# A change to a kernel

A Trainium2 kernel in raw Bass. Each change is traced through the code before it is run; then its result is given, and at the end why.

## The inputs

From the reference program:

~~~python
D_MODEL = 1024
BATCH = 1
SEQ = 256
DEPTH = 1
CHUNK = 64
Q_BLOCK = 128
EPS = 1e-6
D_ATTN = D_MODEL // 2
HEAD_DIM = 64
N_HEADS = D_ATTN // HEAD_DIM
N_IDX_HEADS = 4
IDX_DIM = 64
TOPK_MAX = 256
D_POOL = D_MODEL // 2
POOL_WINDOWS = (2, 4, 8, 16)
N_POOL_GROUPS = len(POOL_WINDOWS)
POOL_GROUP_DIM = D_POOL // N_POOL_GROUPS
N_BRANCH = 2
N_EXPERTS = 32
TOP_K_EXPERTS = 4
D_EXPERT = D_MODEL
SWIGLU_LIMIT = 7.0
SWIGLU_ALPHA = 1.702
_WIDTHS = (D_ATTN, D_ATTN, D_ATTN, N_IDX_HEADS * IDX_DIM, IDX_DIM, N_IDX_HEADS, D_POOL, N_BRANCH * D_MODEL)
D_IN_PROJ = sum(_WIDTHS)
SPLIT_OFFSETS = tuple(int(v) for v in np.cumsum(_WIDTHS)[:-1])
kernel_name = "hybrid_dsa_pool_moe_block"
_drawn_inputs = setup_inputs
def setup_inputs(seed: int = 0) -> dict:
    key = jax.random.key(seed)
    ks = jax.random.split(key, 20)
    f32 = jnp.float32
    nrm = lambda k, shape, s: jax.random.normal(k, shape, f32) * s
    return {
        "x": nrm(ks[0], (BATCH, SEQ, D_MODEL), 1.0),
        "attn_norm_g": 1.0 + nrm(ks[1], (DEPTH, D_MODEL), 0.05),
        "w_in": nrm(ks[2], (DEPTH, D_MODEL, D_IN_PROJ), D_MODEL ** -0.5),
        "q_norm_g": 1.0 + nrm(ks[3], (DEPTH, HEAD_DIM), 0.05),
        "k_norm_g": 1.0 + nrm(ks[4], (DEPTH, HEAD_DIM), 0.05),
        "pool_w": nrm(ks[5], (DEPTH, N_POOL_GROUPS, POOL_GROUP_DIM, POOL_GROUP_DIM), POOL_GROUP_DIM ** -0.5),
        "pool_b": nrm(ks[6], (DEPTH, D_POOL), 0.02),
        "pool_scale": 1.0 + nrm(ks[7], (DEPTH, D_POOL), 0.05),
        "w_branch_attn": nrm(ks[8], (DEPTH, D_ATTN, D_MODEL), D_ATTN ** -0.5),
        "w_branch_pool": nrm(ks[9], (DEPTH, D_POOL, D_MODEL), D_POOL ** -0.5),
        "w_out": nrm(ks[10], (DEPTH, D_MODEL, D_MODEL), D_MODEL ** -0.5),
        "ffn_norm_g": 1.0 + nrm(ks[11], (DEPTH, D_MODEL), 0.05),
        "router_w": nrm(ks[12], (DEPTH, D_MODEL, N_EXPERTS), D_MODEL ** -0.5),
        "router_b": nrm(ks[13], (DEPTH, N_EXPERTS), 0.01),
        "expert_w1": nrm(ks[14], (DEPTH, N_EXPERTS, D_MODEL, 2 * D_EXPERT), D_MODEL ** -0.5),
        "expert_b1": nrm(ks[15], (DEPTH, N_EXPERTS, 2 * D_EXPERT), 0.02),
        "expert_w2": nrm(ks[16], (DEPTH, N_EXPERTS, D_EXPERT, D_MODEL), D_EXPERT ** -0.5),
        "expert_b2": nrm(ks[17], (DEPTH, N_EXPERTS, D_MODEL), 0.02),
    }
def setup_inputs(seed=0):
    import zlib
    import numpy as np
    out = dict(_drawn_inputs(seed))
    spreads = {}
    factors = {'q_norm_g': 4.13, 'k_norm_g': 3.072, 'expert_b1': 5.503, 'expert_b2': 6.362}
    for name, (base, spread) in spreads.items():
        noise = np.random.default_rng([zlib.crc32(name.encode()), seed]).standard_normal(out[name].shape)
        drawn = base * np.exp(spread * noise) if base else spread * noise
        out[name] = __import__('jax').numpy.asarray(drawn.astype(out[name].dtype))
    for name, factor in factors.items():
        out[name] = (out[name] * factor).astype(out[name].dtype)
    return out
~~~

## The kernel

This version passes the check below. Parts that the changes do not touch are left out, as marked.

~~~python
from contextlib import ExitStack
import concourse.bass as bass
from concourse import mybir
F32 = mybir.dt.float32
I32 = mybir.dt.int32
ALU = mybir.AluOpType
ACT = mybir.ActivationFunctionType
AX_X = mybir.AxisListType.X
P = 128
BANK = 512
EPS = 1e-6
CHUNK = 64
# ... lines 13 to 22 left out
def block_kernel(nc, x, attn_norm_g, w_in, q_norm_g, k_norm_g, pool_w, pool_b, pool_scale,
                 w_branch_attn, w_branch_pool, w_out, ffn_norm_g, router_w, router_b,
                 expert_w1, expert_b1, expert_w2, expert_b2, out):
    _, T, D = x.shape
# ... lines 27 to 31 left out
    FE = expert_w2.shape[2]
# ... lines 33 to 54 left out
    CHUNK_N = 4096
    W1_ROWS, W2_ROWS = CHUNK_N // (2 * FE), CHUNK_N // D
    W1_CHUNKS, W2_CHUNKS = KD // W1_ROWS, KD // W2_ROWS
# ... lines 58 to 64 left out
    with ExitStack() as ctx:
# ... lines 66 to 109 left out
        g2_rows = work[0:KD // W1_ROWS, 4, 0:W1_ROWS * P]
# ... lines 111 to 113 left out
        bias_pick = sb("bias_pick", [P, SLOTS])
# ... lines 115 to 118 left out
        before = sb("before", [P, P])
# ... lines 120 to 166 left out
        chunk_used, half_used = sem("chunk_used"), sem("half_used")
        first_gathered, first_hT = sem("first_gathered"), sem("first_hT")
        names = """gain_in idx_late consts inv_ok ident_ok vec_row_ok vec_ps vec_ok x_ss x_rms x_inv inv_diag inv_ps inv_row xT_ps hT_dve hT_act
# ... lines 170 to 174 left out
            most_ok result_dve result_act stored bias_ok""".split()
        s = {n: sem(n) for n in names}
        dve_step, act_step, pool_step = sem("dve_step"), sem("act_step"), sem("pool_step")
        pick_ok, gathered, hTe_ok, gemm1, gate_ok, sig_ok, glu_ok = (
            sem(n) for n in "pick_ok gathered hTe_ok gemm1 gate_ok sig_ok glu_ok".split())
# ... lines 180 to 301 left out
        def w1_dram(e, c):
            rows = W1_ROWS * P
# ... lines 304 to 307 left out
        def w1_wide(e, b):
            rows = 2 * W1_ROWS * P
# ... lines 310 to 324 left out
        def gather_first(pe, tt, half, blocks=range(4)):
            for j in blocks:
                mm = pe.matmul(first_ps[half][:, j * SLOTS:(j + 1) * SLOTS], every(xs[:, tt, :], W1_ROWS, 4 * half + j), pick[:, tt, :],
                               start=(tt == 0 and j == 0), stop=(tt == TT - 1), skip_group_check=True)
            return mm
        def transpose_rows(pe, step=W1_ROWS):
# ... lines 331 to 337 left out
        def up_bias(pe, first=True):
            for q in range(4):
                dst = (ps_gate, ps_lin)[q // 2][SLOTS * (q % 2):SLOTS * (q % 2 + 1), :]
                rows = slice(E * q, E * (q + 1))
                mm = pe.matmul(dst, bias_pick[rows, :], b1_rows[rows, :], start=first, stop=not first, skip_group_check=True)
            return mm
        def up(pe, w, c, rows=range(W1_ROWS), bias_first=True):
            for a in rows:
                k = c * W1_ROWS + a
                at = (k % 4) * P + (k // 4) * SLOTS
                for q in range(4):
                    dst = (ps_gate, ps_lin)[q // 2][SLOTS * (q % 2):SLOTS * (q % 2 + 1), :]
                    col = q * BANK
                    mm = pe.matmul(dst, hTe[:, at:at + SLOTS], w[a][:, col:col + BANK],
                                   start=(k == 0 and not bias_first), stop=(k == KD - 1 and bias_first), skip_group_check=True)
            return mm
# ... lines 354 to 397 left out
        def build_bias_pick(e):
            return nc.vector.tensor_copy(bias_pick[:, :], mod_e[:, bass.ds(e, 1)].to_broadcast([P, SLOTS]))
# ... lines 400 to 406 left out
        def _(sp):
# ... lines 408 to 468 left out
            def wait_used(n):
                is_w1, e, c = chunk_of(n)
                if c == (W1_CHUNKS if is_w1 else W2_CHUNKS) - 1:
                    sp.wait_ge(gemm1 if is_w1 else gemm2, e + 1)
                else:
                    sp.wait_ge(chunk_used, (4 * e - 1 if is_w1 and e else 4 * e + (0 if is_w1 else 6)) + c + 1)
            def load_early(n):
                is_w1, e, c = chunk_of(n)
                src = w1_dram(e, c) if is_w1 else w2_dram(e, c)
                if n in HALVED:
                    sp.wait_ge(half_used, before_it(n) + 1)
# ... lines 480 to 489 left out
            def load_step(i, j):
                e = i * TURN + j
                sp.wait_ge(gemm1, e)
# ... lines 493 to 517 left out
            sp.wait_ge(gemm1, e)
# ... lines 519 to 529 left out
            sp.wait_ge(gemm1, e + 1)
# ... lines 531 to 594 left out
        def _(act):
# ... lines 596 to 612 left out
            act.dma_start(g2_rows, ffn_norm_g[0].rearrange("(c n) -> c n", n=W1_ROWS * P)).then_inc(s["vec_row_ok"], 16)
# ... lines 614 to 619 left out
            act.dma_start(rw[:, :, :].rearrange("p (c k) n -> p c (k n)", k=W1_ROWS), router_w[0].rearrange("(c p k) n -> p c (k n)", p=P, k=W1_ROWS)).then_inc(small_in, 16)
# ... lines 621 to 850 left out
        def _(dve):
# ... lines 852 to 888 left out
            build_bias_pick(0).then_inc(s["bias_ok"], 1)
# ... lines 890 to 957 left out
            nc.vector.tensor_copy(vecs[:, V_G2:V_G2 + KD].rearrange("p (c k) -> p k c", k=W1_ROWS),
                                  bank[7][:, V_G2 - V_PB:V_G2 - V_PB + KD].rearrange("p (k c) -> p k c", k=W1_ROWS)).then_inc(s["vec_ok"], 1)
# ... lines 960 to 1044 left out
            def merge(p, tt, half):
                g, first = gates[:, tt, gate_cols(p - 2, half)], gates[:, tt, gate_cols(GA, half)]
# ... lines 1047 to 1060 left out
                if p == WP:
                    chain.link(last)
                    last = nc.vector.tensor_tensor(first, first, term, ALU.add)
# ... lines 1064 to 1090 left out
                chain.link(nc.vector.max(rt8[:, tt, :], logit[:, tt, :]))
                chain.link(nc.vector.memset(rt8[:, tt, TOP_EXPERTS:8], TAKEN))
                chain.link(nc.vector.match_replace(out=chosen[:, tt, :], in_to_replace=rt8[:, tt, :],
                                                   in_values=logit[:, tt, :], imm_value=TAKEN))
                nc.vector.tensor_scalar(chosen[:, tt, :], chosen[:, tt, :], TAKEN / 2, None, ALU.is_lt).then_inc(s["rt_ok"], 1)
                nc.vector.tensor_scalar(rsum[:, tt, 0:1], rt8[:, tt, 0:1], -1.0, None, ALU.mult).then_inc(s["rt_top"], 1)
            def weigh(tt):
                dve.wait_ge(s["rt_exp"], tt + 1)
                chain.link(nc.vector.tensor_tensor(rexp[:, tt, :], rexp[:, tt, :], chosen[:, tt, :], ALU.mult))
                chain.link(nc.vector.tensor_reduce(rsum[:, tt, 1:2], rexp[:, tt, :], AX_X, ALU.add))
                chain.link(nc.vector.reciprocal(rsum[:, tt, 2:3], rsum[:, tt, 1:2]))
                share = rexp[:, tt, :].rearrange("p (a e) -> p a e", a=1).to_broadcast([P, 4, E])
                nc.vector.tensor_scalar(weight[:, tt, :].rearrange("p (a e) -> p a e", a=4), share, rsum[:, tt, 2:3], None,
                                        ALU.mult).then_inc(s["weight_ok"], 1)
            def locate(tt):
                dve.wait_ge(s["place_ps"], tt + 1)
                chain.link(nc.vector.scalar_tensor_tensor(out=place[:, tt, :], in0=ps_out[:, tt * E:(tt + 1) * E], scalar=1.0,
                                                          in1=chosen[:, tt, :], op0=ALU.add, op1=ALU.mult))
                nc.vector.tensor_scalar(pick[:, tt, :], slot_id[:, 0:SLOTS], place[:, tt, 0:1], inv_x1(tt),
                                        ALU.is_equal, ALU.mult).then_inc(s["first_pick"], 1)
            add_out(1, 0, slice(0, BANK), bank[0][:, :])
            add_out(2, 0, slice(BANK, D), bank[1][:, :])
            add_out(3, 1, slice(0, BANK), bank[2][:, :])
            add_out(4, 1, slice(BANK, BANK + BANK // 2), bank[3][:, 0:BANK // 2])
            dve.wait_ge(s["groups_ps"], 1)
            nc.vector.tensor_copy(weight[:, 0, :], bank[7][:, 0:P]).then_inc(s["groups_sb"], 1)
            choose(0)
            locate(0)
            dve.wait_ge(s["x1T_ps"], 4)
            nc.vector.tensor_copy(x1T[:, 3, 0:2, :], bank[5][:, 0:BANK // 2].rearrange("p (k t) -> p k t", k=2)).then_inc(s["x1T_dve"], 1)
            add_out(5, 1, slice(BANK + BANK // 2, D), bank[0][:, 0:BANK // 2])
            dve.wait_ge(s["x1T_ps"], 5)
            nc.vector.tensor_copy(x1T[:, 3, 2:4, :], bank[1][:, 0:BANK // 2].rearrange("p (k t) -> p k t", k=2)).then_inc(s["x1T_dve"], 1)
            choose(1)
            locate(1)
            weigh(0)
            def rows_in(e, gain_at):
                dve.wait_ge(rowsT_ps, e + 1)
                rowsT_out(gain_at).then_inc(hTe_ok, 1)
            def by_rows(ap):
                return ap.rearrange("p (k n) -> p n k", k=KD)
            def glu(e, wide):
                dve.wait_ge(gemm1, e + 1)
                nc.vector.tensor_scalar(gate_e, ps_gate[:, :], SWIGLU_LIMIT, None, ALU.min).then_inc(gate_ok, 1)
                nc.vector.tensor_scalar(lin_e, ps_lin[:, :], SWIGLU_LIMIT, -SWIGLU_LIMIT, ALU.min, ALU.max).then_inc(lin_ok, 1)
                dve.wait_ge(gate_ok, e + 1)
                dve.wait_ge(lin_ok, 2 * e + 1)
                nc.vector.scalar_tensor_tensor(out=lin_e, in0=lin_e, scalar=1.0, in1=gate_e, op0=ALU.add,
                                               op1=ALU.mult).then_inc(lin_ok, 1)
                dve.wait_ge(lin_ok, 2 * e + 2)
                dve.wait_ge(sig_ok, e + 1)
                if wide:
                    lin, sig = (ap.rearrange("p (n k) -> p n k", k=KD) for ap in (lin_e, sig_e))
                    nc.vector.tensor_tensor(by_rows(act_e), lin, sig, ALU.mult).then_inc(glu_ok, 1)
                else:
                    nc.vector.tensor_tensor(act_e, lin_e, sig_e, ALU.mult).then_inc(glu_ok, 1)
            def glu_last():
                for h in range(2):
                    dve.wait_ge(gemm1, E)
                    nc.vector.tensor_scalar(pairs(gate_e, h), pairs(ps_gate, h), SWIGLU_LIMIT, None, ALU.min).then_inc(gate_ok, 1)
                    nc.vector.tensor_scalar(pairs(lin_e, h), pairs(ps_lin, h), SWIGLU_LIMIT, -SWIGLU_LIMIT,
                                            ALU.min, ALU.max).then_inc(lin_ok, 1)
                for h in range(2):
                    dve.wait_ge(gate_ok, E + h)
                    dve.wait_ge(lin_ok, 2 * E - 1 + h)
                    nc.vector.scalar_tensor_tensor(out=pairs(lin_e, h), in0=pairs(lin_e, h), scalar=1.0, in1=pairs(gate_e, h),
                                                   op0=ALU.add, op1=ALU.mult).then_inc(lin_ok, 1)
                    dve.wait_ge(lin_ok, 2 * E + 1 + h)
                    dve.wait_ge(sig_ok, E + h)
                    nc.vector.tensor_tensor(by_rows(act_last)[:, :, KD // 2 * h:KD // 2 * (h + 1)], pairs(lin_e, h), pairs(sig_e, h),
                                            ALU.mult).then_inc(glu_ok, 1)
            for half, (ready, done) in enumerate(((first_gathered, first_hT), (rowsT_ps, hTe_ok))):
                dve.wait_ge(ready, 1)
                gain = vecs[:, V_G2 + 4 * half:V_G2 + 4 * half + 4].rearrange("p (j a) -> p j a", a=1).to_broadcast([P, 4, SLOTS])
                nc.vector.tensor_tensor(hTe.rearrange("p (j h n) -> p j h n", j=4, h=2)[:, :, half, :],
                                        first_ps[half][:, 0:4 * SLOTS].rearrange("p (j n) -> p j n", j=4), gain, ALU.mult).then_inc(done, 1)
            build_pick(slot_id, 1).then_inc(pick_ok, 1)
            dve.wait_ge(s["place_ps"], TT + 1)
            chain.link(nc.vector.tensor_reduce(most[0:1, 0:1], ps_out[0:1, 2 * E:3 * E], AX_X, ALU.max))
            nc.vector.tensor_copy(most_i[0:1, 0:1], most[0:1, 0:1]).then_inc(s["most_ok"], 1)
            weigh(1)
            dve.wait_ge(s["weight_ok"], TT)
            build_put(slot_id, 0).then_inc(put_ok, 1)
            build_bias_pick(1).then_inc(s["bias_ok"], 1)
            def following(e, gain_at):
                build_bias_pick(e + 1).then_inc(s["bias_ok"], 1)
                rows_in(e + 1, gain_at)
            def next_put(e):
                dve.wait_ge(put_ps, e + 1)
                build_put(slot_id, e + 1).then_inc(put_ok, 1)
            def expert(e, wide, gain_at, first=False):
                glu(e, wide)
                if first:
                    rows_in(1, gain_at)
                else:
                    following(e, gain_at)
                build_pick(slot_id, e + 2).then_inc(pick_ok, 1)
                next_put(e)
            for e in range(TURN):
                expert(e, e >= W2_WIDE, V_G2, e == 0)
            with dve.Fori(0, (E - 2) // TURN - 1) as i:
                for j in range(TURN):
                    expert(i * TURN + TURN + j, True, V_G2W)
            glu(E - 2, True)
            following(E - 2, V_G2W)
            next_put(E - 2)
            glu_last()
            most_reg = dve.value_load(most_i[0:1, 0:1], min_val=0, max_val=T)
            with dve.If(most_reg > FIRST_SLOTS):
                with dve.Fori(0, PASSES) as r:
                    dve.wait_ge(acc_done, r * (2 * TT * E) + 2 * TT)
                    nc.vector.tensor_scalar(slot_id[:, :], slot_id[:, :], float(SLOTS), None, ALU.add).then_inc(f_ids, 1)
                    with dve.Fori(0, E) as e:
                        n = r * E + e
                        dve.wait_ge(f_ids, r + 1)
                        dve.wait_ge(acc_done, n * (2 * TT) + 2 * TT)
                        build_bias_pick(e)
                        build_pick(slot_id, e)
                        build_put(slot_id, e).then_inc(f_pick, 1)
                        dve.wait_ge(f_rowsT, n + 1)
                        rowsT_out().then_inc(f_hT, 1)
                        dve.wait_ge(f_g1, n + 1)
                        nc.vector.tensor_scalar(gate_e, ps_gate[:, :], SWIGLU_LIMIT, None, ALU.min).then_inc(f_gate, 1)
                        nc.vector.tensor_scalar(lin_e, ps_lin[:, :], SWIGLU_LIMIT, -SWIGLU_LIMIT, ALU.min, ALU.max).then_inc(f_lin, 1)
                        dve.wait_ge(f_gate, n + 1)
                        dve.wait_ge(f_lin, n + 1)
                        nc.vector.scalar_tensor_tensor(out=lin_e, in0=lin_e, scalar=1.0, in1=gate_e, op0=ALU.add,
                                                       op1=ALU.mult).then_inc(f_half, 1)
                        dve.wait_ge(f_half, n + 1)
                        dve.wait_ge(f_sig, n + 1)
                        nc.vector.tensor_tensor(act_e, lin_e, sig_e, ALU.mult).then_inc(f_glu, 1)
                dve.wait_ge(acc_done, 2 * TT * (PASSES * E + 1))
            for tt in range(TT):
                j, cols = 3 * tt, slice(tt * BANK, (tt + 1) * BANK)
                dve.wait_ge(acc_done, j + 1)
                nc.vector.tensor_tensor(xs[:, tt, cols], xs[:, tt, cols], acc[j][:, :], ALU.add).then_inc(s["result_dve"], 1)
        @block.tensor
        def _(pe):
            def idle_product(n):
                for _ in range(n):
                    pe.matmul(bank[7][:, 0:P], ident[:, :], ident[:, :], start=True, stop=True)
            pe.wait_ge(s["ident_ok"], 1)
            idle_product(6)
            pe.wait_ge(s["gain_in"], 16)
            pe.transpose(ps_out[:, V_G1:V_PB], gain_rows[:, :], ident[0:8, 0:8]).then_inc(s["vec_ps"], 1)
            for tt in range(TT):
                pe.wait_ge(x_in[tt], 16)
                for b in range(2):
                    for j in range(4):
                        mm = pe.transpose(bank[2 * tt + b][:, j * P:(j + 1) * P], xs[:, tt, (4 * b + j) * P:(4 * b + j + 1) * P], ident[:, :])
                    mm.then_inc(s["xT_ps"], 1)
            def index(half):
                w = block_w(B_IDX, W_IDX)
                for b in range(2):
                    for k in range(half * KD // 2, (half + 1) * KD // 2):
                        mm = pe.matmul(bank[4][:, b * T + CHUNK:(b + 1) * T], w[:, k, b * P:(b + 1) * P], hT[:, k, CHUNK:T],
                                       start=(b == 0 and k == 0), stop=(k == KD - 1), skip_group_check=True)
                if half:
                    mm.then_inc(s["idx_ps"], 1)
                for k in range(half * KD // 2, (half + 1) * KD // 2):
                    mm = pe.matmul(bank[5][0:ID + IH, 0:T], w[:, k, IH * ID:W_IDX], hT[:, k, :],
                                   start=(k == 0), stop=(k == KD - 1), skip_group_check=True)
                if half:
                    mm.then_inc(s["idx_ps"], 1)
            idle_product(3)
            pe.wait_ge(s["hT_dve"], 3)
            pe.wait_ge(*block_landed(B_IDX))
            index(0)
            pe.wait_ge(s["consts"], 1)
            pe.wait_ge(s["inv_diag"], TT)
            for tt in range(TT):
                mm = pe.matmul(bank[7][:, tt * P:(tt + 1) * P], ones[:, :], weight[:, tt, :], start=True, stop=True)
            mm.then_inc(s["inv_ps"], 1)
            pe.wait_ge(s["hT_act"], 4)
            pe.wait_ge(s["idx_late"], 16)
            index(1)
# ... lines 1267 to 1373 left out
            for a in range(W1_ROWS):
                at = V_G2 - V_PB + a * W1_CHUNKS
                mm = pe.transpose(bank[7][:, at:at + W1_CHUNKS], every(g2_rows, W1_ROWS, a), ident[0:W1_CHUNKS, 0:W1_CHUNKS])
# ... lines 1377 to 1477 left out
                if k == KD - 1:
                    mm.then_inc(s["out_ps"], 1)
            def transpose_x1(tt, blocks, ps):
                for j, k in enumerate(blocks):
                    mm = pe.transpose(ps[:, j * P:(j + 1) * P], every(xs[:, tt, :], W1_ROWS, k), ident[:, :])
                mm.then_inc(s["x1T_ps"], 1)
            def route_by_groups():
                for k in range(KD):
                    c = k % 4
                    mm = pe.matmul(bank[7][E * c:E * (c + 1), 0:P], rw[:, k, :], x1T[:, k // 4, c, :], start=(k < 4), stop=(k >= 4),
                                   skip_group_check=True, tile_position=(0, E * c))
                mm.then_inc(s["groups_ps"], 1)
            def add_groups():
                pe.wait_ge(s["groups_sb"], 1)
                pe.matmul(bank[7][:, 2 * P:2 * P + E], weight[:, 0, :], mod_e[:, :], start=True, stop=True).then_inc(s["logits2_ps"], 1)
            def route(blocks):
                for k in blocks:
                    mm = pe.matmul(bank[2][:, 0:E], x1T[:, 2 + k // 4, k % 4, :], rw[:, k, :], start=(k == 0), stop=(k == KD - 1))
                if k == KD - 1:
                    mm.then_inc(s["logits2_ps"], 1)
            def place_tokens(tt):
                pe.wait_ge(s["rt_ok"], tt + 1)
                for at, w in (((0, before), (E, ones), (2 * E, ones)), ((E, before),))[tt]:
                    mm = pe.matmul(ps_out[:, at:at + E], w[:, :], chosen[:, tt, :], start=(tt == 0 and at == 0),
                                   stop=True, skip_group_check=True)
                mm.then_inc(s["place_ps"], 1)
            def count_tokens():
                pe.matmul(ps_out[:, 2 * E:3 * E], ones[:, :], chosen[:, 1, :], start=False, stop=True,
                          skip_group_check=True).then_inc(s["place_ps"], 1)
            def transpose_weight():
                pe.wait_ge(s["weight_ok"], TT)
                for tt in range(TT):
                    mm = pe.transpose(ps_out[:, T + tt * P:T + (tt + 1) * P], weight[:, tt, :], ident[:, :])
                mm.then_inc(s["weight_ps"], 1)
            def add_x1(j):
                pe.matmul(acc[j][:, :], ident[:, :], xs[:, j // 2, (j % 2) * BANK:(j % 2 + 1) * BANK], start=False, stop=True,
                          skip_group_check=True)
            def start_acc():
                pe.wait_ge(s["weightT_sb"], 1)
                pe.wait_ge(b2_in, 16 * 4)
                for j in range(2 * TT):
                    rows = slice(E * j, E * (j + 1))
                    pe.matmul(acc[j][:, :], weightT[rows, (j // 2) * P:(j // 2 + 1) * P], b2_rows[rows, :],
                              start=True, stop=True, skip_group_check=True)
            pe.wait_ge(*block_landed(B_WO))
            lo, hi = slice(0, BANK), slice(BANK, D)
            hi_a, hi_b = slice(BANK, BANK + BANK // 2), slice(BANK + BANK // 2, D)
            pe.wait_ge(s["mT_sb"], 2)
            project_out(0, lo, bank[0][:, :])
            pe.wait_ge(s["c22_ok"], WP + 1)
            transpose_merged(3, 1, 1)
            pe.wait_ge(s["merge_ok"], 1)
            transpose_merged(4, 1, 0)
            pe.wait_ge(*block_landed(B_WO + 1))
            project_out(0, hi, bank[1][:, :])
            pe.wait_ge(s["mT_sb"], 2 * TT)
            project_out(1, lo, bank[2][:, :])
            pe.wait_ge(s["x1_ok"], 2)
            transpose_x1(0, range(0, 4), bank[4])
            transpose_x1(0, range(4, 8), bank[5])
            project_out(1, hi_a, bank[3][:, 0:BANK // 2])
            pe.wait_ge(s["rw_ok"], 1)
            pe.wait_ge(s["x1T_act"], 2)
            route_by_groups()
            pe.wait_ge(s["x1_ok"], 3)
            transpose_x1(1, range(0, 4), bank[4])
            project_out(1, hi_b, bank[0][:, 0:BANK // 2], range(0, 1))
            add_groups()
            project_out(1, hi_b, bank[0][:, 0:BANK // 2], range(1, 6))
            pe.wait_ge(s["consts"], 2 + G)
            place_tokens(0)
            pe.wait_ge(s["x1_ok"], 4)
            transpose_x1(1, range(4, 6), bank[5])
            project_out(1, hi_b, bank[0][:, 0:BANK // 2], range(6, 8))
            pe.wait_ge(s["x1T_act"], 3)
            route(range(0, 3))
            pe.wait_ge(s["x1_ok"], 5)
            transpose_x1(1, range(6, 8), bank[1])
            route(range(3, 4))
            pe.wait_ge(s["x1T_dve"], 1)
# ... lines 1558 to 1577 stand in the diff
            def up_whole(w, c):
                return up(pe, w, c)
            def down_wide(w, c):
                return down(pe, w, c, wide=True)
            def up_first():
                pe.wait_ge(first_hT, 1)
                for c in range(W1_CHUNKS):
                    w, landed = chunk_at(0, w1_chunk(0, c))
# ... lines 1586 to 1595 stand in the diff
                    pe.wait_ge(s["bias_ok"], e + 1)
                    pe.wait_ge(actT_sb, e)
                    up_bias(pe)
                pe.wait_ge(hTe_ok, e + 1)
                for c in range(W1_CHUNKS):
                    w, landed = chunk_at(i, w1_chunk(j, c))
                    pe.wait_ge(*landed)
                    mm = up_chunk(w, c)
                    if c < W1_CHUNKS - 1:
                        mm.then_inc(chunk_used, 1)
                mm.then_inc(gemm1, 1)
            def up_last():
                pe.wait_ge(s["bias_ok"], E)
                pe.wait_ge(actT_sb, E - 1)
                up_bias(pe)
                pe.wait_ge(hTe_ok, E)
                for c in range(W1_CHUNKS):
                    w, landed = chunk_halves(w1_chunk(E - 1, c)), chunk_landed(w1_chunk(E - 1, c))
                    pe.wait_ge(*landed)
                    mm = up_whole(w, c)
                mm.then_inc(gemm1, 1)
            def down_expert(i, j, down_chunk):
                e = i * TURN + j
                pe.wait_ge(actT_sb, e + 1)
                pe.wait_ge(put_sb, e + 1)
                for c in range(W2_CHUNKS):
                    w, landed = chunk_at(i, w2_chunk(j, c))
                    pe.wait_ge(*landed)
                    mm = down_chunk(w, c)
                    if c < W2_CHUNKS - 1:
                        mm.then_inc(chunk_used, 1)
                mm.then_inc(gemm2, 1)
            def down_tail(e, c, ps, actT):
                for i, (a, b) in enumerate(TAIL[e, c]):
                    pe.wait_ge(tail_in(e, c, i), 16)
                    mm = down(pe, chunk_halves(w2_chunk(e, c)), c, range(a, b), ps, actT, True)
                return mm
            def gather_expert(e):
                pe.wait_ge(pick_ok, e)
                for tt in range(TT):
                    mm = gather(pe, tt)
                mm.then_inc(gathered, 1)
            def transpose_act_expert(e, wide):
                pe.wait_ge(glu_ok, e + 1)
                (transpose_act_wide if wide else transpose_act)(pe).then_inc(actT_ps, 1)
            def transpose_rows_expert(e, wide):
                pe.wait_ge(rows_ok, e)
                transpose_rows(pe, 2 * W1_ROWS if wide else W1_ROWS).then_inc(rowsT_ps, 1)
            def transpose_put_expert(e):
                pe.wait_ge(put_ok, e + 1)
                transpose_put(pe).then_inc(put_ps, 1)
            up_first()
            gather_expert(1)
            pe.wait_ge(s["bias_ok"], 2)
            pe.wait_ge(gate_ok, 1)
            pe.wait_ge(lin_ok, 1)
            up_bias(pe)
            transpose_rows_expert(1, False)
            transpose_put_expert(0)
            pe.wait_ge(glu_ok, 1)
            transpose_act(pe, range(4), bank[3]).then_inc(actT_ps, 1)
            def step(i, j, up_chunk, down_chunk, act_wide, rows_wide, first=False):
                e = i * TURN + j
                up_expert(i, j + 1, up_chunk, first)
                if first:
                    pe.wait_ge(put_sb, 1)
                    transpose_weight()
                gather_expert(e + 2)
                if first:
                    pe.wait_ge(actT_sb, 1)
                    start_acc()
                down_expert(i, j, down_chunk)
                transpose_act_expert(e + 1, act_wide)
                transpose_rows_expert(e + 2, rows_wide)
                pe.wait_ge(out_ok, e + 1)
                scatter(pe)
                transpose_put_expert(e + 1)
            for j in range(TURN):
                step(0, j, up_early, down_early, j + 1 >= W2_WIDE, j + 2 >= W1_WIDE, j == 0)
                if j in (1, 2):
# ... lines 1676 to 1701 left out
            with pe.If(most_reg > FIRST_SLOTS):
                with pe.Fori(0, PASSES * E) as n:
# ... lines 1704 to 1711 left out
                    up_bias(pe)
                    pe.wait_ge(f_w, n * (16 * PASS_DMAS) + 16 * PASS_DMAS)
                    for c in range(W1_CHUNKS):
                        mm = up(pe, ring_halves(c), c)
# ... lines 1716 to 1745 left out
~~~

## The check

Each version is built for the chip and then run in the instruction-level simulator with its race detector on. The run must end, and the outputs must be finite and agree with the reference within bounds. A version can fail by a data race, a semaphore race, a deadlock, NaN or inf, wrong values, a read of memory that it has not written, or a refusal by the build. The simulator fills memory that was never written with NaN and refuses most reads of bytes that still belong to an earlier tile.

## Change 1, to the kernel above

~~~diff
--- before.py
+++ after.py
@@ -1558,20 +1558,17 @@
             route(range(4, 6))
             pe.wait_ge(s["x1T_dve"], 2)
             route(range(6, 8))
-            pe.wait_ge(s["bias_ok"], 1)
-            up_bias(pe)
             pe.wait_ge(s["first_pick"], 1)
-            gather_first(pe, 0, 0, range(0, 2))
+            gather_first(pe, 0, 0)
+            gather_first(pe, 0, 1, range(0, 2))
             place_tokens(1)
-            gather_first(pe, 0, 0, range(2, 4))
-            gather_first(pe, 0, 1)
+            gather_first(pe, 0, 1, range(2, 4))
             pe.wait_ge(s["first_pick"], 2)
             gather_first(pe, 1, 0).then_inc(first_gathered, 1)
             gather_first(pe, 1, 1).then_inc(rowsT_ps, 1)
-            count_tokens()
-            def up_early(w, c):
-                up(pe, w, c, range(0, 1)).then_inc(half_used, 1)
-                return up(pe, w, c, range(1, W1_ROWS))
+            def up_early(w, c, bias_first=True):
+                up(pe, w, c, range(0, 1), bias_first).then_inc(half_used, 1)
+                return up(pe, w, c, range(1, W1_ROWS), bias_first)
             def down_early(w, c):
                 down(pe, w, c, range(0, W2_ROWS // 2)).then_inc(half_used, 1)
                 return down(pe, w, c, range(W2_ROWS // 2, W2_ROWS))
@@ -1586,10 +1583,13 @@
                     pe.wait_ge(*landed)
                     if c == 2:
                         pe.wait_ge(hTe_ok, 1)
-                    mm = up_early(w, c)
+                    mm = up_early(w, c, bias_first=False)
                     if c < W1_CHUNKS - 1:
                         mm.then_inc(chunk_used, 1)
-                mm.then_inc(gemm1, 1)
+                    if c == 1:
+                        count_tokens()
+                pe.wait_ge(s["bias_ok"], 1)
+                up_bias(pe, first=False).then_inc(gemm1, 1)
             def up_expert(i, j, up_chunk, first=False):
                 e = i * TURN + j
                 if not first:
~~~

### Trace

1. The diff, hunk by hunk.
- Hunk 1a: `pe.wait_ge(s["bias_ok"], 1)` and `up_bias(pe)` leave their place before the first gathers. Touches `ps_gate`, `ps_lin`, `bias_pick`, `b1_rows`.
- Hunk 1b: the `gather_first` calls are reordered around `place_tokens(1)`. Touches `first_ps[0]`, `first_ps[1]`, `ps_out`.
- Hunk 1c: `count_tokens()` is removed after the gathers, and `up_early` gains `bias_first`. Touches `ps_out[:, 2E:3E]`, `place_ps`.
- Hunk 2: `up_first` runs with `bias_first=False`, issues `count_tokens()` after chunk 1, then waits on `bias_ok` and ends with `up_bias(pe, first=False).then_inc(gemm1, 1)`.

2. Numbers. D = FE = 1024, KD = 8, `W1_ROWS` = 4096 // 2048 = 2, `W1_CHUNKS` = 4, E = 32, TT = 2. The slice `SLOTS * (q % 2):SLOTS * (q % 2 + 1)` fits 128 partitions only for SLOTS ≤ 64; the definition of SLOTS is left out.

3. Gather flags. The rule is `start=(tt == 0 and j == 0)`. The new order is (tt 0, half 0, j 0..3), (tt 0, half 1, j 0..1), `place_tokens(1)`, (tt 0, half 1, j 2..3), then tt 1 for both halves. Each half still begins with j = 0 and `start` set; j = 1..3 find clear bits and overwrite, and tt 1 adds. Can `place_tokens(1)` clear the bits of the open group of half 1? Its flag is `start=(tt == 0 and at == 0)`, false for tt = 1, so it clears nothing. The mapping of `first_ps` to banks is left out.

4. Does moving `place_tokens(1)` later block anything? It waits for `rt_ok >= 2`, raised by `choose(1)`, which follows `route(range(6, 8))`, issued earlier. The six gathers ahead of it need only `first_pick >= 1` from `locate(0)`. `locate(1)` waits for `place_ps >= 2` and raises `first_pick` to 2, for which the PE waits only after `place_tokens(1)`. No cycle forms.

5. Accumulation flags of expert 0. With `bias_first=False`, `start=(k == 0 and not bias_first)` is true at c = 0, a = 0, for q = 0..3. q = 0 and 1 write `ps_gate` partitions 0..SLOTS-1 and SLOTS..2·SLOTS-1; q = 2 and 3 do the same in `ps_lin`. Does the start of q = 1 clear the bits of q = 0? The Trainium skill, "PSUM — Partial Sum Buffer", states that a first matmul clears bits over its bank and only the quadrants it writes. `up_bias(first=True)` starts the same four destinations, followed by accumulation, and gives right sums for every other expert, so the two ranges lie in separate quadrants. k = 1..7 accumulate with neither flag. `up_bias(first=False)` has `start=False, stop=True` and adds the bias onto set bits. The sum is the same set of terms.

6. Does any start-matmul between k = 0 and the bias touch these banks? The one added instruction is `count_tokens`, with `start=False`, into `ps_out`. It clears no bits.

7. First write to `ps_gate` and `ps_lin`. It was `up_bias` just after `route(range(6, 8))`; it is now the k = 0 matmul after `pe.wait_ge(first_hT, 1)`. Every earlier reader of those banks that was ordered before the old point is ordered before the later one. The removed wait `bias_ok >= 1` reappears directly before the only reader of `bias_pick` it guarded. Whether the load of `b1_rows` is waited on is decided in lines left out; the read only moves later in the PE stream.

8. `gemm1`. It still increments once for expert 0, now on the q = 3 bias matmul. The Trainium skill, "TensorE: Matmul & The Clock Gate", states that matmuls start and end in program order, so this increment covers chunk 3's weight reads and all four bias writes. `glu(0)` waits for `gemm1 >= 1`, and `wait_used` for the last chunk uses the same value. `chunk_used` increments at c = 0, 1, 2 and `half_used` once per chunk, both unchanged.

9. `count_tokens` later. It reads `chosen[:, 1, :]`, covered by `rt_ok >= 2` in `place_tokens(1)`, and adds onto the bits set by `place_tokens(0)` at columns 64..95. `place_ps` runs 1, 2, 3 in the same order. The VectorE wait `place_ps >= TT + 1` = 3 comes after both `hTe` writes, which raise `first_hT` and `hTe_ok`. The PE reaches `count_tokens` after c = 1 with only `first_hT >= 1` and the landed chunks, and `hTe_ok >= 1` is needed at c = 2. No cycle here. The read of `ps_out` in `locate(1)` finishes before `first_pick` = 2, which the PE has waited for. Other `ps_out` users in the left-out ScalarE code cannot be traced.

10. `bias_pick` is a single buffer `[P, SLOTS]`. The first two writers: `build_bias_pick(0)` early, raising `bias_ok` to 1, and `build_bias_pick(1).then_inc(s["bias_ok"], 1)` after `build_put(slot_id, 0)`. What orders the second write after the read by expert 0's `up_bias`? In the passing version `up_bias` preceded the gathers and `count_tokens`, so `first_gathered >= 1`, `rowsT_ps >= 1` and `place_ps >= 3` each implied the read was finished.

11. The same question in the new version. The last VectorE waits before `build_bias_pick(1)` are `first_gathered >= 1`, `rowsT_ps >= 1`, `place_ps >= 3`, `rt_exp >= 2` in `weigh(1)`, `weight_ok >= 2`, and any inside `chain.link`, `build_pick` or `build_put`, whose bodies are left out. The latest PE event among the printed ones is `count_tokens`, after chunk 1. The bias matmuls come after chunks 2 and 3. The first `gemm1` wait on VectorE is in `glu(0)`, after `build_bias_pick(1)`. In the other direction, the PE waits only for `bias_ok >= 1`. So the write of expert 1's selector and the four reads `bias_pick[rows, :]` are ordered neither way.

12. Timing. After `place_ps` = 3, VectorE has a reduce, a copy, the four instructions of `weigh(1)`, `build_put` and the copy into `bias_pick`. The PE has 16 matmuls of 512 columns and two chunk loads to wait for. The overwrite can land before or during the bias read, and expert 0 then receives expert 1's bias.

13. The wait `bias_ok >= 1` itself. The increment to 2 is no longer ordered with it. In program terms the value 1 comes from VectorE's earlier instruction, but the wait may now be met with the semaphore at 1 or at 2. The two increments come from one engine on a rising counter, and the first always suffices, so this is a weaker suspicion than step 11; it would, however, be met just before the reads.

14. Later experts. `following(e)` builds the next selector after `glu(e)`, which waits for `gemm1 >= e + 1`; the `up_bias` for expert 1 waits for `bias_ok >= 2`, `gate_ok`, `lin_ok`. These lines are untouched, and the default `bias_first=True` keeps `up_early(w, c)` in `up_expert` as it was.

15. Weighing. Flags, counts and deadlock questions close in steps 3 to 9. The missing order of step 11 holds on every schedule: no printed semaphore links `build_bias_pick(1)` with `up_bias(pe, first=False)`. It ranks first. The semaphore overlap of step 13 is possible and ranks second; wrong values from the swapped bias would show only at the end. The forecast is a data race on `bias_pick` between the VectorE write and the TensorE read.

Verdict before the run: it fails with a data race (chance of passing: 5 in 100).

### Result

The version failed with a data race.

~~~text
RaceCondition: Single-core race (core 0)
READ(bias_pick) without proper synchronization with prior op WRITE(bias_pick) which is DVE instruction #227, but this READ is only synchronized with DVE instructions through #216.
Prior Instruction I-1342 : DVE TensorCopy out=[dt.float32@bias_pick_set:[[64, 128], [1, 64]]] in=[dt.float32@mod_e_set+1:[[32, 128], [0, 64]]]  update:S[bias_ok]++1
Current Instruction I-2379 :  PE Matmult wait:S[bias_ok]>=1 out=[dt.float32@bank4_set:[[512, 64], [1, 512]]] in=[dt.float32@b1_rows_set:[[512, 32], [1, 512]], dt.float32@bias_pick_set:[[64, 32], [1, 64]]] start_tensor_calc=False stop_tensor_calc=True tile_size=(32, 64) tile_position=(0, 0) 
~~~

## Trying a fix

Step 11 found this fault: DVE #227 is `build_bias_pick(1)`, while the PE read at `bias_ok` >= 1 is synchronized only through DVE #216. The overwrite must wait for expert 0's last bias matmul, which raises `gemm1` to 1; waiting there keeps the moved bias in place.

~~~diff
--- before.py
+++ after.py
@@ -1172,4 +1172,5 @@
             dve.wait_ge(s["weight_ok"], TT)
             build_put(slot_id, 0).then_inc(put_ok, 1)
+            dve.wait_ge(gemm1, 1)
             build_bias_pick(1).then_inc(s["bias_ok"], 1)
             def following(e, gain_at):
~~~

The overwrite and the increment of `bias_ok` to 2 now follow all four bias reads and the PE's wait for 1. No cycle appears: `glu(0)` already waits for `gemm1` >= 1 as the next VectorE step, and the PE needs `bias_ok` >= 2 only after raising it. `gemm1` reaches 2 only after `rows_in(1)`, hence after this wait. The remaining risk is a hidden conflict in left-out lines, such as ScalarE's use of `ps_out`; it weighs little. Chance of passing: 91 in 100.

The patched version passed the check.

The pass confirms that the added wait orders the overwrite behind expert 0's bias reads without a deadlock; the patched version was not run on a chip. The patch cures the fault and keeps the reordered gathers, the later `count_tokens()` and the bias at the end. It gives up the overlap of `build_bias_pick(1)` with expert 0's matmuls, which one buffer cannot allow once the bias is read after them. No printed place shows the same slip.

## Why change 1 failed

The code and the message give the rule: a write and a read of the same bytes on two engines need a semaphore between them. In the passing kernel `up_bias(pe)` preceded the gathers, so `first_gathered >= 1` put the read before the overwrite. A chip would be harmed too, since its engines synchronize only through semaphores and expert 0 can receive expert 1's bias (not run).

The trace in hindsight. Step 11 decided it, built on step 10, and both hold. Steps 2, 3, 7, 9 and 11 noted left-out lines; step 5 inferred the quadrants from the passing code. The message's shape `[1, 64]` gives SLOTS = 64, so the two ranges of step 5 are partitions 0 to 63 and 64 to 127, in separate quadrants. The message also shows the write landing before the read, as step 12 allowed. Step 13's overlap was not reported and is no race: the increment to 2 is ordered after the increment to 1 that the wait counts, since VectorE makes both. In the patched version it also follows the PE's wait, through `gemm1 >= 1`.

To carry over. When a compute instruction's read of a buffer that is rewritten moves later in its engine's stream, find the next writer on another engine and check that a wait ahead of the write, directly or through a chain of semaphores, needs an increment attached to the reading instruction or to a later compute instruction or drain of its engine.
